# A change to a kernel

A Trainium2 kernel in raw Bass. Each change is traced through the code before it is run; then its result is given, and at the end why.

## The inputs

From the reference program:

~~~python
D_MODEL = 1024
BATCH = 1
SEQ = 512
DEPTH = 1
GRID_W = 64
CTX_LEN = 256
N_MIXERS = 4
D_FF = 4 * D_MODEL
N_MOD = 6
EPS = 1e-6
CONV_W = 3
HG_HEAD_DIM = 128
HG_HEADS = D_MODEL // HG_HEAD_DIM
HG_CHUNK = 32
S5_GROUP = 16
S5_GROUPS = D_MODEL // S5_GROUP
S5_STATE = 64
S5_DT_MIN = 1e-3
S5_DT_MAX = 1e-1
NA_HEADS = 16
NA_HEAD_DIM = D_MODEL // NA_HEADS
NA_ROWS = 8
NA_COLS = 16
NA_STRIP = 2 * NA_COLS
DEPTH_2 = 2
N_ATTN_HEADS = 8
HEAD_DIM = D_MODEL // 16
ATTN_DIM = N_ATTN_HEADS * HEAD_DIM
Q_BLOCK = 128
FORGET_BIAS_MEAN = 3.0
POOL_WINDOWS = (2, 4, 8, 16)
N_POOL_GROUPS = len(POOL_WINDOWS)
POOL_GROUP_DIM = D_MODEL // 8
POOL_DIM = N_POOL_GROUPS * POOL_GROUP_DIM
EVEN_IN_DIM = 3 * ATTN_DIM + N_ATTN_HEADS + POOL_DIM
EVEN_MIX_DIM = ATTN_DIM + POOL_DIM
CONV_DIM = D_MODEL
CONV_WIDTH = 31
D_FF_2 = 2816
FFN_CONV_WIDTH = 3
N_EVEN = (DEPTH_2 + 1) // 2
N_ODD = DEPTH_2 // 2
_drawn_inputs = setup_inputs
def setup_inputs(seed=0):
    out = dict(first_inputs(seed))
    for name, value in second_inputs(seed + 1).items():
        if name != "x":
            out[name + "_2"] = value
    return out
def setup_inputs(seed=0):
    import zlib
    import numpy as np
    out = dict(_drawn_inputs(seed))
    spreads = {}
    factors = {'norm_gains': 3.136,
     'even_q_norm_g_2': 6.268,
     'even_k_norm_g_2': 4.957,
     'odd_dw_b_2': 3.386,
     'odd_ln_b_2': 6.951,
     'ffn_conv_b_2': 3.341,
     'odd_norm_g_2': 3.405,
     'odd_ln_g_2': 3.218}
    for name, (base, spread) in spreads.items():
        noise = np.random.default_rng([zlib.crc32(name.encode()), seed]).standard_normal(out[name].shape)
        drawn = base * np.exp(spread * noise) if base else spread * noise
        out[name] = jnp.asarray(drawn.astype(out[name].dtype))
    for name, factor in factors.items():
        out[name] = (out[name] * factor).astype(out[name].dtype)
    return out
~~~

## The kernel

This version passes the check below. Parts that the changes do not touch are left out, as marked.

~~~python
from contextlib import ExitStack
import concourse.bass as bass
from concourse import mybir
F32 = mybir.dt.float32
F32R = mybir.dt.float32r
ALU = mybir.AluOpType
ACT = mybir.ActivationFunctionType
AX = mybir.AxisListType
ds = bass.ds
P = 128
T = 512
TB = T // P
D = 1024
DC = D // P
F1 = 4 * D
F2 = 2816
NG = F2 // P
HEADS, DH = 8, 64
WINDOWS = (2, 4, 8, 16)
WINDOW_STEPS = sum(w.bit_length() - 1 + w - 1 for w in WINDOWS)
TAPS = 31
PADU = TAPS - 1
TAPS_PE = (0, 3, 4, 4, 4, 5, 9, 13)
TAPS_ADD = (10, 10, 10, 10, 10, 10, 9, 7)
TAPS_EARLY = 10
TAPS_DVE = tuple(TAPS - a - b for a, b in zip(TAPS_PE, TAPS_ADD))
RING = 6
POOL_SUMS = 4
EPS = 1e-6
UW = 256
MASKED = 1e30
LN_EXP, SILU, SIGMOID = "natural_log_exp_and_others", "silu_and_others", "sigmoid_and_others"
U_SCIN, U_SCOUT, U_MLP = 0, 12, 16
U_EVEN = U_MLP + 32
U_EOUT = U_EVEN + 8
U_PW1 = U_EOUT + 4 + 34
U_PW2 = U_PW1 + 8
U_FFN = (U_EOUT + 4, U_PW2 + 4)
U_END = U_FFN[1] + 34
GROUPS = ((0, 4, 8), (4, 4, 8), (8, 3, 6))
ROWS, TILE_ROWS = {}, []
# ... lines 42 to 52 left out
VT = len(TILE_ROWS)
TILE_COL = [sum(TILE_ROWS[:t]) for t in range(VT)]
S_EPS, S_BF, S_CS, S_MOD, S_DUMP = 0, 1, 2, 10, 58
S_MN, S_RS, S_RR = 112, 120, 128
S_GS0, S_MG0, S_GS1, S_MG1, S_Q8, S_RT = 66, 74, 82, 90, 98, 100
ST_X0, ST_Y0, ST_X1, ST_Y1, ST_X2, ST_F0, ST_X3, ST_F1 = range(8)
def summed(a):
    return (a // 2 + 1, (a + 1) // 2) if a < 8 else (a - 3, 4)
def window_mods(u):
    first = 8 + u + (u + 2) // 3
    return range(first, first + (2 if u % 3 == 0 else 1))
def scaled_tap(n, k):
    return sum(TAPS_ADD[:n]) + k
def added_tap(n, k):
    return scaled_tap(n, k) - n - 1
SUMMED_BY_PE = (ST_X1, ST_X2)
def summed_before(stat):
    return stat - sum(other < stat for other in SUMMED_BY_PE)
ROOT_LATE = (ST_X2, ST_F0, ST_F1)
def program(nc, i, out):
    ctx = ExitStack()
    with ctx:
        base = (nc.sbuf_base + 63) // 64 * 64
        def at(name, kib, shape, dt=F32):
            return nc.alloc_sbuf_tensor_at(name, shape, dt, offset=base + int(kib * 1024))
        def sem(name):
            return ctx.enter_context(nc.semaphore(name))
        X = at("X", 0, [P, DC, T])
        XH = at("XH", 16, [P, DC, T], F32R)
        XL = at("XL", 32, [P, DC, T], F32R)
        OT = at("OT", 16, [P, TB, T])
        PS = at("PS", 24, [P, 4, T])
        HH = at("HH", 48, [P, 8, T], F32R)
        HL = at("HL", 64, [P, 8, T], F32R)
        VROW = at("VROW", 48, [P, VT, P])
        CR = at("CR", 48, [97, HEADS, T])
        UP = at("UP", 64, [P, 4, 16 + T])
        PA = at("PA", 72.5, [P, 2, 16 + T])
        RAW = at("RAW", 80, [P, 2, 8, UW])
        WH = at("WH", 96, [P, 2, 8, UW], F32R)
        WL = at("WL", 112, [P, 2, 8, UW], F32R)
        Y = at("Y", 128, [P, DC, T])
        XROW = at("XROW", 128, [P, TB, D])
        QK = at("QK", 128, [P, 8, T])
        UPAD = at("UPAD", 128, [P, DC, PADU + T])
        VCOL = at("VCOL", 145, [P, sum(TILE_ROWS)])
        MACC = at("MACC", 148.5, [P, 6 * D])
        SQT = at("SQT", 148.5, [P, 8, T])
        V = at("V", 164.5, [P, TB, T])
        CV = at("CV", 148.5, [P, DC, T])
        ARAW = at("ARAW", 172.5, [P, 2, 8, UW])
        FRAW = at("FRAW", 172.5, [P, 8, P])
        FH = at("FH", 176.5, [P, 8, P], F32R)
        FL = at("FL", 180.5, [P, 8, P], F32R)
        DG = at("DG", 172.5, [P, 2, max(TAPS_PE), P])
        PIVOT = at("PIVOT", 186.5, [P, T])
        CP = at("CP", 48, [P, 8, T])
        PRD = at("PRD", 64, [P, RING, T])
        SQS = at("SQS", 76, [P, T])
        WP = at("WP", 184.5, [P, 4, P])
        QS = at("QS", 172.5, [97, 2, T])
        KS = at("KS", 176.5, [97, 2, T])
        PR = at("PR", 180.5, [P, 2, T])
        PT = at("PT", 188.5, [P, 2, T])
        TA = at("TA", 188.5, [P, 2, T])
        TF = at("TF", 192.5, [P, 2, T])
        CA = at("CA", 188.5, [8, 2, 256 + T])
        ZP = at("ZP", 196.5, [P, 2, 2 + T])
        R = at("R", 200.75, [P, T])
        SQ = at("SQ", 202.75, [P, T])
        IDENT = at("IDENT", 204.75, [P, P])
        ONES = at("ONES", 205.25, [P, P])
        BD = at("BD", 205.75, [P, P])
        MASK = at("MASK", 206.25, [P, P])
        small = at("small", 206.75, [P, 136])
        PS_ = ctx.enter_context(nc.psum_tensor("PSUM", [P, 8, T], F32))
        ST_BANK, COL_BANK = 4, 5
        S_BANKS = (2, 3, 6, 7)
        TURN_BANKS, LAST_BANKS = (6, 7, 4, 5), (2, 3, 6, 7)
        TAP_BANKS, SUM_BANK, SQUARE_BANK = ((4, 5), (6, 7)), 4, 5
        def col(name, k=0, n=1):
            t, r = ROWS[name]
            return VCOL[:, ds(k + (TILE_COL[t] + r), n)] if not isinstance(k, int) else \
                VCOL[:, TILE_COL[t] + r + k:TILE_COL[t] + r + k + n]
        def sc_(k, n=1):
            return small[:, k:k + n]
        s_raw = [sem("unit_loaded_even"), sem("unit_loaded_odd")]
# ... lines 140 to 144 left out
        s_vin0, s_vin, s_vin2 = sem("first_vectors_loaded"), sem("vectors_loaded"), sem("bf_loaded")
        s_const, s_const0 = sem("constants_ready"), sem("constants_cleared")
        s_xt, s_xe, s_vt, s_ve = sem("x_turned"), sem("x_copied"), sem("vectors_turned"), sem("vectors_copied")
        s_cs, s_sm = sem("silu_c"), sem("small_vector_step")
        s_ar = [sem("mod_weights_even"), sem("mod_weights_odd")]
# ... lines 150 to 168 left out
        a_t, a_tc, a_o, a_oe = (sem("attn_" + x) for x in ("turned", "copied", "out", "out_copied"))
        a_ot, a_h = sem("attn_out_turned"), sem("attn_out_hi")
        g_s, g_u, g_v, g_o, g_d, g_m = (sem("conf_" + x) for x in
                                        ("sigmoid", "input", "tap", "scaled_sum_added", "diagonals", "taps_pe"))
        g_p, g_a, g_x, g_z, g_n, g_c, g_k = (sem("conf_" + x) for x in
                                             ("scaled_taps", "scaled_taps_added", "chunk", "first_chunks_centred",
                                              "first_mean", "first_mean_copied", "minus_mean_weights"))
# ... lines 176 to 183 left out
        def wview(name, layer=0):
            return i[name][layer].rearrange("(k p) n -> p k n", p=P)
        @block.sync
        def _(sp):
            def load(u, j, w, c0, k0=0, kn=8):
                if not (isinstance(u, int) and u < 2):
                    sp.wait_ge(s_lo, u * 2 - 2)
                sp.dma_start(RAW[:, j, 0:kn, :], w[:, k0:k0 + kn, ds(c0, UW)]).then_inc(s_raw[j], 16)
            def load_mod(a):
                if a in (3, 5, 7, 9):
                    sp.wait_ge(s_ap, summed(a - 2)[1])
                elif a >= 2:
                    sp.wait_ge(s_ad, summed(a - 2)[0])
                sp.dma_start(ARAW[:, a % 2], ada[:, :, a * UW:a * UW + UW]).then_inc(s_ar[a % 2], 16)
            ada = wview("ada_w")
            x_rows = i["x"][0].rearrange("(b p) d -> p b d", p=P)
            def rows(name, ap, n):
                t, r = ROWS[name]
                sp.dma_start(VROW[r:r + n, t, :], ap).then_inc(s_vin if t else s_vin0, 16)
            def r128(ap):
                return ap.rearrange("(r p) -> r p", p=P)
# ... lines 205 to 209 left out
            load_mod(1)
            sp.dma_start(XROW[:, :, :], x_rows).then_inc(s_xin, 16)
            rows("even_norm", r128(i["even_norm_g_2"][0]), 8)
            rows("odd_norm", r128(i["odd_norm_g_2"][0]), 8)
# ... lines 214 to 273 left out
            def feed_forward(layer):
                up, down = wview("ffn_w_up_2", layer), wview("ffn_w_down_2", layer)
                u = U_FFN[layer]
                for first, steps, kn in GROUPS:
                    with sp.Fori(0, steps) as it:
                        load(it * 2 + u, 0, up, it * UW + first * UW)
                        load(it * 2 + (u + 1), 1, up, it * UW + (F2 + first * UW))
                    u += 2 * steps
                    with sp.Fori(0, 2) as it:
                        for j in range(2):
                            load(it * 2 + (u + j), j, down, it * (2 * UW) + j * UW, 2 * first, kn)
                    u += 4
# ... lines 286 to 295 left out
            feed_forward(1)
            rows_out = out[0].rearrange("(b p) d -> p b d", p=P)
            for n in range(3):
                sp.wait_ge(s_yc, 2 * n + 4)
                sp.dma_start(rows_out[:, :, n * UW:n * UW + UW], XROW[:, :, n * UW:n * UW + UW]).then_inc(s_out, 16)
            for b in range(TB):
                sp.wait_ge(s_ya, b + 1)
                sp.dma_start(out[0, b * P:b * P + P, 3 * UW:D], XROW[:, b, 3 * UW:D]).then_inc(s_out, 16)
            sp.wait_ge(s_out, 16 * (3 + TB))
        @block.gpsimd
        def _(pool):
            for m, v in ((IDENT, 0.0), (ONES, 1.0), (BD, 0.0), (MASK, 0.0)):
                pool.memset(m[:, :], v).then_inc(s_const0, 1)
            pool.memset(sc_(S_EPS), EPS).then_inc(s_const, 1)
            pool.wait_ge(s_const0, 4)
            pool.affine_select(out=IDENT[:, :], in_=IDENT[:, :], compare_op=ALU.not_equal, fill=1.0, base=0,
                               pattern=[[-1, P]], channel_multiplier=1).then_inc(s_const, 1)
            pool.affine_select(out=MASK[:, :], in_=MASK[:, :], compare_op=ALU.is_ge, fill=MASKED, base=0,
                               pattern=[[-1, P]], channel_multiplier=1).then_inc(s_const, 1)
            for h in range(2):
                pool.wait_ge(s_const, 3 + h)
                pool.memset(BD[h * DH:h * DH + DH, h * DH:h * DH + DH], 1.0).then_inc(s_const, 1)
            pool.wait_ge(s_const, 5)
            pool.memset(ZP[:, :, 0:1], 0.0).then_inc(s_const, 1)
            pool.wait_ge(s_const, 6)
            pool.memset(ZP[:, :, T + 1:T + 2], 0.0).then_inc(s_const, 1)
            pool.wait_ge(s_mm, U_MLP + 32)
            pool.memset(UP[:, :, 0:16], 0.0).then_inc(s_zero, 1)
            pool.wait_ge(e_u, 4)
            pool.wait_ge(s_mm, U_EVEN + 8)
# ... lines 326 to 331 left out
                    dst = PS[:, g, :] if last else PA[:, step % 2, lo:]
                    if step:
                        pool.wait_ge(e_w, step)
                    pool.tensor_tensor(dst, src[:, lo:], src[:, lo - have:16 + T - have], ALU.add).then_inc(e_w, 1)
                    src, have, step = PA[:, step % 2, :], 2 * have, step + 1
            for g, w in enumerate(WINDOWS):
                for t in range(w - 1):
                    pool.wait_ge(e_w, step)
                    pool.tensor_scalar(PS[:, g, t:t + 1], PS[:, g, t:t + 1], float(w) / (t + 1), 0.0,
                                       ALU.mult, ALU.add).then_inc(e_w, 1)
                    step += 1
            pool.wait_ge(a_s, 8 * (HEADS // 2))
            pool.memset(MASK[:, :], -1.0 / P).then_inc(g_k, 1)
            def add_scaled(n):
                for k in range(1, TAPS_ADD[n]):
                    before = added_tap(n, k)
                    pool.wait_ge(g_p, scaled_tap(n, k) + 1)
                    if before:
                        pool.wait_ge(g_a, before)
                    pool.tensor_tensor(CP[:, n, :], CP[:, n, :], PRD[:, before % RING, :], ALU.add).then_inc(g_a, 1)
            def add_sums(n):
                pool.wait_ge(g_x, n + 1)
                pool.wait_ge(n_p, n - 1)
                pool.tensor_tensor(SQ[:, :], SQ[:, :], CV[:, n, :], ALU.add).then_inc(n_p, 1)
                pool.wait_ge(n_q, n + 1)
                pool.wait_ge(n_b, n - 1)
                pool.tensor_tensor(SQS[:, :], SQS[:, :], TA[:, n % 2, :], ALU.add).then_inc(n_b, 1)
# ... lines 359 to 361 left out
            pool.wait_ge(g_c, 1)
            pool.tensor_tensor(CP[:, 0, :], CV[:, 0, :], PIVOT[:, :], ALU.add).then_inc(g_z, 1)
            pool.tensor_tensor(CV[:, 1, :], CV[:, 1, :], PIVOT[:, :], ALU.add).then_inc(g_z, 1)
            add_scaled(4)
            pool.wait_ge(g_z, 2)
            pool.tensor_tensor(SQ[:, :], CP[:, 0, :], CV[:, 1, :], ALU.add).then_inc(n_p, 1)
            pool.wait_ge(n_q, 2)
            pool.tensor_tensor(SQS[:, :], TA[:, 0, :], TA[:, 1, :], ALU.add).then_inc(n_b, 1)
# ... lines 370 to 376 left out
        def _(act):
            def hi_half(u, j, half, kn=8):
                if half == 0:
                    if not (isinstance(u, int) and u < 2):
                        act.wait_ge(s_mm, u - 1)
                    act.wait_ge(s_raw[j], (u - j) * 8 + 16)
                    if isinstance(u, int) and U_PW1 <= u < U_PW2:
                        act.wait_ge(s_gate[j], (u - U_PW1 - j) * 8 + 16)
                a, b = (0, 4) if half == 0 else (4, kn)
                act.activation(WH[:, j, a:b, :], RAW[:, j, a:b, :], ACT.Copy).then_inc(s_hi, 1)
            def prep_late(u):
                hi_half(u, 1, 0)
                hi_half(u, 1, 1)
            def square(stat, m, src):
                q = 8 * stat + m
                act.wait_ge(s_xu, q + 1)
                if m_at_least(m, 2):
                    if stat in SUMMED_BY_PE:
                        act.wait_ge(s_sqp, 7 * SUMMED_BY_PE.index(stat) + m - 1)
                    else:
                        act.wait_ge(s_sqa, m + (9 * summed_before(stat)))
                act.activation(TF[:, m % 2 if isinstance(m, int) else 0, :], src, ACT.Square).then_inc(s_sqr, 1)
            def m_at_least(m, n):
                return not isinstance(m, int) or m >= n
            def rms(stat, scale):
                act.wait_ge(s_ss, stat + 1)
                act.activation(R[:, :], PS_[:, ST_BANK, :], ACT.Ln, bias=sc_(S_EPS), scale=scale).then_inc(s_ln, 1)
                act.wait_ge(s_ln, stat + 1)
                act.activation(R[:, :], R[:, :], ACT.Exp, scale=-0.5).then_inc(s_r, 1)
            def split_shift(m, gs, sh):
                for c in range(DC):
                    act.wait_ge(sp_t, 8 * m + c + 1)
                    act.activation(TF[:, c % 2, :], TA[:, c % 2, :], ACT.Identity, scale=sc_(gs + c),
                                   bias=sc_(sh + c)).then_inc(sp_y, 1)
                    act.wait_ge(sp_y, 8 * m + c + 1)
                    act.activation(XH[:, c, :], TF[:, c % 2, :], ACT.Copy).then_inc(sp_h, 1)
            def split(m, gain, k):
                for c in range(DC):
                    act.wait_ge(sp_t, 8 * m + c + 1)
                    act.activation(XH[:, c, :], TA[:, c % 2, :], ACT.Copy, scale=col(gain, k + c)).then_inc(sp_h, 1)
            def split_unscaled(stat, c, gain, k):
                act.wait_ge(s_xu, 8 * stat + c + 1)
                act.activation(XH[:, c, :], X[:, c, :], ACT.Copy, scale=col(gain, k + c)).then_inc(sp_g, 1)
            act.wait_ge(s_ve, 1)
            act.activation(sc_(S_CS, 8), col("c", 0, 8), ACT.Silu).then_inc(s_cs, 1)
# ... lines 422 to 431 left out
            for u in range(12):
# ... lines 433 to 441 left out
                if u % 3 == 2:
                    for c in range(2):
                        n = 2 * step + c
                        act.wait_ge(c_g, n + 1)
                        act.activation(HH[:, n, :], TA[:, c, :], ACT.Copy).then_inc(c_h, 1)
            for u in range(12, 16):
                if u < 15:
# ... lines 449 to 486 left out
            act.wait_ge(s_fw, 16)
            act.activation(FH[:, :, :], FRAW[:, :, :], ACT.Copy).then_inc(s_fh, 1)
            for c in range(DC):
                split_unscaled(ST_X2, c, "even_norm", 0)
# ... lines 491 to 518 left out
            def decay_rows(n):
                act.wait_ge(e_cr, 32)
                act.wait_ge(a_qk, 2 * n + 2)
                act.activation(QS[64:65, n % 2, :], CR[64:65, n, :], ACT.Copy).then_inc(a_row, 1)
                act.activation(KS[96:97, n % 2, :], CR[96:97, n, :], ACT.Copy).then_inc(a_row, 1)
            decay_rows(0)
            decay_rows(1)
            for s in range(4 * HEADS + 2):
# ... lines 527 to 533 left out
                if s >= 2:
                    k, n = s - 2, ((s - 2) % 4 + 1) * P
                    act.wait_ge(a_t, k + 1)
                    if k >= 2:
                        act.wait_ge(a_o, k - 1)
                    act.activation(PT[:, k % 2, 0:n], PS_[:, 4 + k % 2, 0:n], ACT.Copy).then_inc(a_tc, 1)
                if s % 4 == 1 and 5 <= s < 4 * HEADS - 4:
                    decay_rows(s // 4 + 1)
            for c in range(4):
                act.wait_ge(a_ot, 16)
                act.activation(HH[:, c, :], PS_[:, c, :], ACT.Copy).then_inc(a_h, 1)
            for g in range(4):
                act.wait_ge(s_pm, g + 1)
                act.activation(HH[:, 4 + g, :], PS_[:, 4 + g, :], ACT.Copy, scale=col("pool_scale", g)).then_inc(e_ph, 1)
            def out_window(stat, u, n, gain, k):
                for c in range(2):
                    split_unscaled(stat, n + c, gain, k)
                    square(stat, n + c, X[:, n + c, :])
                hi_half(u + 2, u % 2, 0)
                hi_half(u + 2, u % 2, 1)
# ... lines 554 to 556 left out
            def turned_copy(nth, n):
                b = nth % 2 * 2
                act.wait_ge(s_yt, nth + 1)
                act.activation(XROW[:, b:b + 2, n * UW:n * UW + UW],
                               PS_[:, TURN_BANKS[nth % 4], :].rearrange("p (b n) -> p b n", b=2), ACT.Copy
                               ).then_inc(s_yc, 1)
            def feed_forward(layer, next_stat):
# ... lines 564 to 566 left out
                for first, steps, kn in GROUPS:
                    with act.Fori(0, steps) as it:
                        for j, half in ((0, 0), (1, NG)):
                            hi_half(it * 2 + (u + 2 + j), j, 0)
                            for c in range(2):
# ... lines 572 to 575 left out
                                act.activation(TA[:, c, :], ZP[:, c, 2:T + 2], ACT.Identity,
                                               scale=col(f"fw{layer}2", it * 2 + (half + 2 * first + c)),
                                               bias=col(f"fb{layer}", it * 2 + (half + 2 * first + c))).then_inc(f_t, 1)
                            hi_half(it * 2 + (u + 2 + j), j, 1)
                            for c in range(2):
# ... lines 581 to 583 left out
                                else:
                                    act.wait_ge(f_p, it * 2 + (t0 // 2 + 2 * first + c + 1))
                                    act.activation(HH[:, ds(it * 2 + c, 1), :], TF[:, c:c + 1, :], ACT.Copy).then_inc(f_h, 1)
                    u += 2 * steps
                    last = first + steps == 11
# ... lines 589 to 593 left out
                    else:
                        if next_stat is not None:
                            act.preload_act_table_set(LN_EXP)
                        else:
                            for half in range(2):
                                turned_copy(half, 3)
                        for v in range(u, u + 4):
                            if v + 2 < U_END and not (next_stat is not None and v == u + 3):
# ... lines 602 to 612 left out
            def square_chunk(n):
                if n < 2:
                    act.wait_ge(g_z, n + 1)
                else:
                    act.wait_ge(g_x, n + 1)
                    if n <= POOL_SUMS + 2:
                        act.wait_ge(n_b, max(1, n - 2))
                    else:
                        act.wait_ge(n_s, n - POOL_SUMS - 2)
                act.activation(TA[:, n % 2, :], CV[:, n, :] if n else CP[:, 0, :], ACT.Square).then_inc(n_q, 1)
            act.preload_act_table_set(SIGMOID)
            for n in range(DC):
                j = n % 2
                act.wait_ge(s_mm, U_PW1 + n + 1)
                if n >= 2:
                    act.wait_ge(g_u, n - 1)
                act.activation(TF[:, j, :], PS_[:, 2 * j + 1, :], ACT.Sigmoid).then_inc(g_s, 1)
                hi_half(U_PW1 + n + 2, j, 0)
                hi_half(U_PW1 + n + 2, j, 1)
                if n >= 3:
                    act.wait_ge(g_m, n - 2)
                for k in range(TAPS_PE[n]):
                    act.activation(DG[:, j, k, :], IDENT[:, :], ACT.Copy,
                                   scale=col("dw_w0", 8 * (TAPS - TAPS_PE[n] + k) + n)).then_inc(g_d, 1)
                if n == 2:
                    act.wait_ge(g_n, 1)
                    act.activation(PIVOT[:, :], PS_[:, TAP_BANKS[0][0], :], ACT.Copy).then_inc(g_c, 1)
                if n == DC - 1:
                    square_chunk(5)
                act.wait_ge(g_u, n + 1)
                for k in range(TAPS_ADD[n]):
                    if n == DC - 1 and k == 5:
                        square_chunk(6)
                    tap, before = TAPS_DVE[n] + k, added_tap(n, k)
                    if k and before >= RING:
                        act.wait_ge(g_a, before - RING + 1)
                    act.activation(PRD[:, before % RING, :] if k else CP[:, n, :], UPAD[:, n, tap:tap + T], ACT.Copy,
                                   scale=col("dw_w0", 8 * tap + n)).then_inc(g_p, 1)
                if n == 4:
# ... lines 652 to 667 left out
            for c in range(DC):
                act.wait_ge(n_t, c + 1)
                if c >= 2:
                    act.wait_ge(s_x, 48 + c - 1)
                act.activation(TF[:, c % 2, :], CV[:, c, :] if c else CP[:, 0, :], ACT.Silu, scale=col("ln_g", c),
                               bias=col("ln_b", c)).then_inc(n_a, 1)
                act.wait_ge(n_a, c + 1)
                act.activation(HH[:, c, :], TF[:, c % 2, :], ACT.Copy).then_inc(n_h, 1)
            act.preload_act_table_set(LN_EXP)
            for u in range(U_PW2, U_PW2 + 4):
# ... lines 678 to 684 left out
        def _(dve):
            tt, stt = dve.tensor_tensor, dve.scalar_tensor_tensor
            def lo_half(u, j, half, kn=8):
                dve.wait_ge(s_hi, u * 2 + (half + 1))
                a, b = (0, 4) if half == 0 else (4, kn)
                tt(WL[:, j, a:b, :], RAW[:, j, a:b, :], WH[:, j, a:b, :].bitcast(F32), ALU.subtract).then_inc(s_lo, 1)
            def prep_late(u):
                lo_half(u, 1, 0)
                lo_half(u, 1, 1)
            def clear_sum(stat):
                dve.memset(SQ[:, :], 0.0).then_inc(s_sqa, 1)
            def add_square(stat, m):
                dve.wait_ge(s_sqr, 8 * stat + m + 1)
                dve.wait_ge(s_sqa, 9 * summed_before(stat) + 1 + m)
                tt(SQ[:, :], SQ[:, :], TF[:, m % 2, :], ALU.add).then_inc(s_sqa, 1)
            def banks(j, c):
                return PS_[:, 2 * j + c, :]
            def mod_unit(a):
                dve.wait_ge(s_ar[a % 2], 16 * (a // 2 + 1))
                dst = MACC[:, a * UW:a * UW + UW]
                for k in range(8):
                    w, s = ARAW[:, a % 2, k, :], sc_(S_CS + k)
                    if k == 0:
                        dve.tensor_scalar(dst, w, s, None, ALU.mult).then_inc(s_as, 1)
                        continue
                    dve.wait_ge(s_as, 7 * (summed(a)[0] - 1) + k)
                    stt(dst, w, s, dst, ALU.mult, ALU.add).then_inc(s_as if k < 7 else s_ad, 1)
            def split(m, gs=None, gain=None, k=0):
                dve.wait_ge(s_r, (ST_X0, ST_X1, ST_X3)[m] + 1)
                def scaled(c):
                    tt(TA[:, c % 2, :], X[:, c, :], R[:, :], ALU.mult).then_inc(sp_t, 1)
# ... lines 716 to 728 left out
            def lo_unscaled(stat, c, gain, k):
                dve.wait_ge(sp_g, 8 * ROOT_LATE.index(stat) + c + 1)
                stt(XL[:, c, :], X[:, c, :], col(gain, k + c), XH[:, c, :].bitcast(F32), ALU.mult, ALU.subtract
                    ).then_inc(s_x, 1)
            def post_norm(stat, nth, gate, gain=None):
                dve.wait_ge(s_r, stat + 1)
                def scaled(c):
                    tt(TA[:, c % 2, :], Y[:, c, :], R[:, :], ALU.mult).then_inc(s_pn, 1)
# ... lines 737 to 746 left out
                if gain is not None:
                    lo_unscaled(stat + 1, DC - 1, gain, 0)
            def residual_window(u, j, n, stat=None, dst=X, first=False, prep=True, gain=None, k=0):
                dve.wait_ge(s_mm, u + 1)
                for c in range(2):
# ... lines 752 to 771 left out
            for t in range(VT):
                n = TILE_ROWS[t]
                dve.wait_ge(s_vt, t + 1)
                dve.tensor_copy(VCOL[:, TILE_COL[t]:TILE_COL[t] + n], PS_[:, 6 + t % 2, 0:n]).then_inc(s_ve, 1)
                if t == 0:
                    dve.wait_ge(s_const, 7)
# ... lines 778 to 926 left out
            def scaled_head(n):
                lo, hi, pair = n % 2 * DH, n % 2 * DH + DH, n // 2
                if n >= 2:
                    dve.wait_ge(a_s, 4 * n - 4)
                stt(QS[0:DH, n % 2, :], QK[lo:hi, pair, :], small[lo:hi, S_Q8:S_Q8 + 1], SQT[lo:hi, pair, :],
                    ALU.mult, ALU.mult).then_inc(a_qk, 1)
                stt(KS[0:DH, n % 2, :], QK[lo:hi, pair + 4, :], col("k_g")[lo:hi, :], SQT[lo:hi, pair + 4, :],
                    ALU.mult, ALU.mult).then_inc(a_qk, 1)
# ... lines 935 to 1020 left out
            def pw1_window(n):
                j = n % 2
                dve.wait_ge(s_mm, U_PW1 + n + 1)
                dve.wait_ge(g_s, n + 1)
                tt(UPAD[:, n, PADU:], PS_[:, 2 * j, :], TF[:, j, :], ALU.mult).then_inc(g_u, 1)
                dve.wait_ge(g_u, n + 1)
                dve.tensor_copy(sc_(S_DUMP), sc_(S_EPS)).then_inc(s_ev, 1)
                lo_half(U_PW1 + n + 2, j, 0)
                lo_half(U_PW1 + n + 2, j, 1)
            def taps(n):
                done, single = sum(TAPS_DVE[:n]), n == DC - 1
                a, b = (PS_[:, bank, :] for bank in TAP_BANKS[n % 2])
                for tap in range(TAPS_DVE[n]):
                    if tap == TAPS_EARLY and n + 1 < DC:
                        pw1_window(n + 1)
                    src, w = UPAD[:, n, tap:tap + T], col("dw_w0", 8 * tap + n)
                    if tap == 0:
                        dve.tensor_scalar(b, src, w, col("dw_b", n), ALU.mult, ALU.add).then_inc(g_v, 1)
                        continue
                    if tap == 1 and n == 0:
                        dve.tensor_scalar(a, src, w, None, ALU.mult).then_inc(g_v, 1)
                        continue
                    if tap == 1 and not single:
                        dve.wait_ge(g_m, n)
                    if single:
                        dve.wait_ge(g_v, done + tap)
                    elif tap >= 2:
                        dve.wait_ge(g_v, done + (tap - 1))
                    acc = a if tap % 2 and not single else b
                    stt(acc, src, w, acc, ALU.mult, ALU.add).then_inc(g_v, 1)
                dve.wait_ge(g_v, done + TAPS_DVE[n])
                dve.wait_ge(g_a, added_tap(n, TAPS_ADD[n]))
                tt(CP[:, n, :], b, CP[:, n, :], ALU.add).then_inc(g_o, 1)
                dve.wait_ge(g_o, n + 1)
                if single:
                    dve.wait_ge(g_m, n)
                tt(CV[:, n, :], a, CP[:, n, :], ALU.add).then_inc(g_x, 1)
            dve.wait_ge(s_zero, 5)
            pw1_window(0)
# ... lines 1060 to 1064 left out
            def chunk(c):
                return CV[:, c, :] if c else CP[:, 0, :]
            def centred(c):
                stt(chunk(c), PS_[:, SUM_BANK, :], -1.0 / D, chunk(c), ALU.mult, ALU.add).then_inc(n_c, 1)
            def normed(c):
                dve.wait_ge(n_c, c + 1)
                tt(chunk(c), chunk(c), R[:, :], ALU.mult).then_inc(n_t, 1)
# ... lines 1072 to 1089 left out
            for b in range(TB):
                dve.wait_ge(s_yr, b + 1)
                tt(XROW[:, b, 3 * UW:D], PS_[:, LAST_BANKS[b], 0:UW], XROW[:, b, 3 * UW:D], ALU.add).then_inc(s_ya, 1)
        @block.tensor
        def _(pe):
            def product(u, j, mh, ml, kn=8, ready=None, base_=0, stat=None):
                if not (isinstance(u, int) and u < 2):
                    pe.wait_ge(s_ev, u - 1)
                for k in range(kn):
                    if k == 0 or k == 4:
                        pe.wait_ge(s_lo, u * 2 + (k // 4 + 1))
                    pe.wait_ge(ready, base_ + k + 1)
                    if stat is not None and k == 5:
                        channel_sum(stat)
                    for c in range(2):
                        wh, wl = (w[:, j, k, c * P:c * P + P] for w in (WH, WL))
                        o = PS_[:, 2 * j + c, :]
                        pe.matmul(o, wh, mh[:, k, :], start=(k == 0), stop=False)
                        pe.matmul(o, wh, ml[:, k, :], start=False, stop=False)
                        mm = pe.matmul(o, wl, mh[:, k, :], start=False, stop=(k == kn - 1))
                mm.then_inc(s_mm, 1)
            def x_units(u0, n, base_):
                with pe.Fori(0, n // 2) as it:
                    for j in range(2):
                        product(it * 2 + (u0 + j), j, XH, XL, 8, s_x, base_)
            def h_units(u0, n, base_, kn=8):
                with pe.Fori(0, n // 2) as it:
                    for j in range(2):
                        product(it * 2 + (u0 + j), j, HH, HL, kn, s_h, base_)
            def keep_busy(n, bank=7):
                for _ in range(n):
                    pe.matmul(PS_[:, bank, :], IDENT[:, :], VCOL[:, 0:T], start=True, stop=True)
            def channel_sum(stat):
                pe.wait_ge(s_sqa, 9 * summed_before(stat) + 9)
                if stat:
                    pe.wait_ge(s_r, stat)
                pe.matmul(PS_[:, ST_BANK, :], ONES[:, :], SQ[:, :], start=True, stop=True).then_inc(s_ss, 1)
            def square_to_sum(stat, m):
                pe.wait_ge(s_sqr, 8 * stat + m + 1)
                pe.matmul(PS_[:, ST_BANK, :], ONES[:, :], TF[:, m % 2, :], start=(m == 0), stop=(m == DC - 1)
                          ).then_inc(s_sqp if m < DC - 1 else s_ss, 1)
            def channel_sum_of_squares(stat):
                pe.wait_ge(s_r, stat)
                for m in range(DC):
                    square_to_sum(stat, m)
            def mod_product(a):
                pe.wait_ge(s_ar[a % 2], 16 * (a // 2 + 1))
                pe.wait_ge(s_cs, 1)
                for n in range(2):
                    for k in range(8):
                        mm = pe.matmul(PS_[:, COL_BANK, 2 * a + n:2 * a + n + 1], ARAW[:, a % 2, k, n * P:n * P + P],
                                       sc_(S_CS + k), start=(k == 0), stop=(k == 7))
                mm.then_inc(s_ap, 1)
            pe.wait_ge(s_const, 7)
            pe.wait_ge(s_vin0, 16 * 4)
            for t in range(VT):
                n = TILE_ROWS[t]
                if t == 1:
                    pe.wait_ge(s_vin, 16 * (7 + 4 + 2 + 8))
                if t >= 2:
                    pe.wait_ge(s_ve, t - 1)
                pe.transpose(PS_[:, 6 + t % 2, 0:n], VROW[0:n, t, :], IDENT[0:n, 0:n]).then_inc(s_vt, 1)
                if t == 0:
                    pe.wait_ge(s_xin, 16)
                    for c in range(DC):
                        if c >= 4:
                            pe.wait_ge(s_xe, c - 3)
                        for b in range(TB):
                            tr = pe.transpose(PS_[:, c % 4, b * P:b * P + P], XROW[:, b, c * P:c * P + P], IDENT[:, :])
                        tr.then_inc(s_xt, 1)
                    mod_product(1)
                    channel_sum(ST_X0)
            for a in (3, 5, 7):
                mod_product(a)
            pe.wait_ge(s_ad, 4)
            for n in (0, 1, 4, 5, 8, 9, 12, 13):
                mm = pe.matmul(PS_[:, COL_BANK, n:n + 1], MACC[:, n * P:n * P + P], ONES[:, 0:1], start=True, stop=True)
            mm.then_inc(s_ac, 1)
            pe.wait_ge(s_xe, 8)
            pe.wait_ge(s_ve, VT)
            keep_busy(2)
            for u in range(12):
                product(u, u % 2, XH, XL, 8, s_x, 0)
            for u in range(12, 16):
                if u == 14:
                    pe.wait_ge(s_ad, 20)
                    pe.wait_ge(s_sm, 1)
                    for n in range(16, 48):
                        mm = pe.matmul(PS_[:, COL_BANK, n:n + 1], MACC[:, n * P:n * P + P], ONES[:, 0:1], start=True,
                                       stop=True)
                    mm.then_inc(s_ac, 1)
                product(u, u % 2, HH, HL, 8, s_h, 0)
            keep_busy(2)
# ... lines 1183 to 1196 left out
            for k in range(8):
# ... lines 1198 to 1200 left out
                o = PS_[:, COL_BANK, :]
                pe.matmul(o, FH[:, k, :], XH[:, k, :], start=(k == 0), stop=False)
                pe.matmul(o, FH[:, k, :], XL[:, k, :], start=False, stop=False)
                mm = pe.matmul(o, FL[:, k, :], XH[:, k, :], start=False, stop=(k == 7))
                if k == 7:
                    mm.then_inc(s_f, 1)
                for c in range(2):
                    wh, wl = (w[:, 0, k, c * P:c * P + P] for w in (WH, WL))
# ... lines 1209 to 1212 left out
                if k == 7:
                    mm.then_inc(s_mm, 1)
                square_to_sum(ST_X2, k)
            product(U_EVEN + 1, 1, XH, XL, 8, s_x, 16)
            pe.wait_ge(s_r, ST_X2 + 1)
            for b in range(TB):
                mm = pe.matmul(PS_[:, ST_BANK, b:b + 1], R[0:1, b * P:b * P + P], ONES[0:1, 0:1], start=True, stop=True)
            mm.then_inc(s_rt, 1)
            for j in range(2):
                product(U_EVEN + 2 + j, j, XH, XL, 8, s_x, 16)
            def head_sums(n0):
                for n in (n0, n0 + 1):
                    pe.wait_ge(e_sq, n + 1)
                    if n >= 2:
                        pe.wait_ge(e_ln, n - 1)
                    pe.matmul(PS_[:, 6 + n % 2, :], BD[:, :], SQT[:, n, :], start=True, stop=True).then_inc(s_hn, 1)
            for j in range(2):
                u = U_EVEN + 4 + j
                pe.wait_ge(s_ev, u - 1)
                pe.wait_ge(s_lo, 2 * u + 2)
                for b in range(TB):
                    o = PS_[:, 2 * j + b // 2, b % 2 * UW:b % 2 * UW + UW]
                    for k in range(8):
                        xh, xl = (x[:, k, b * P:b * P + P] for x in (XH, XL))
                        pe.matmul(o, xh, WH[:, j, k, :], start=(k == 0), stop=False)
                        pe.matmul(o, xl, WH[:, j, k, :], start=False, stop=False)
                        mm = pe.matmul(o, xh, WL[:, j, k, :], start=False, stop=(k == 7))
                mm.then_inc(s_mm, 1)
                head_sums(2 * j)
            for j in range(2):
# ... lines 1243 to 1247 left out
            pe.wait_ge(e_r, 8)
            pe.wait_ge(s_ev, U_EVEN + 8)
            keep_busy(3, 2)
            for s in range(4 * HEADS + 3):
                if s < 4 * HEADS:
                    h, qb, n = s // 4, s % 4, (s % 4 + 1) * P
                    pe.wait_ge(a_qk, 2 * h + 2)
                    pe.wait_ge(a_row, 2 * h + 2)
                    if s >= 4:
                        pe.wait_ge(a_e, s - 3)
                    bank = PS_[:, S_BANKS[s % 4], :]
                    pe.matmul(bank[:, 0:n], QS[:, h % 2, qb * P:qb * P + P], KS[:, h % 2, 0:n], start=True, stop=True)
                    pe.matmul(bank[:, n - P:n], IDENT[:, :], MASK[:, :], start=False, stop=True,
                              skip_group_check=True).then_inc(a_s, 1)
                if 2 <= s < 4 * HEADS + 2:
                    k = s - 2
                    pe.wait_ge(a_e, k + 1)
                    if k >= 2:
                        pe.wait_ge(a_tc, k - 1)
                    for b in range(k % 4 + 1):
                        tr = pe.transpose(PS_[:, 4 + k % 2, b * P:b * P + P], PR[:, k % 2, b * P:b * P + P], IDENT[:, :])
                    tr.then_inc(a_t, 1)
                if s >= 3:
                    k = s - 3
                    pe.wait_ge(a_tc, k + 1)
                    if k >= 2:
                        pe.wait_ge(a_oe, k - 1)
                    for b in range(k % 4 + 1):
                        mm = pe.matmul(PS_[:, k % 2, 0:DH], PT[:, k % 2, b * P:b * P + P],
                                       V[:, b, k // 4 * DH:k // 4 * DH + DH], start=(b == 0), stop=(b == k % 4))
                    mm.then_inc(a_o, 1)
            pe.wait_ge(a_oe, 32)
            for c in range(4):
                for b in range(TB):
                    pe.transpose(PS_[:, c, b * P:b * P + P], OT[:, b, c * P:c * P + P], IDENT[:, :]).then_inc(a_ot, 1)
            pe.wait_ge(s_wp, 16)
            for g in range(4):
                pe.wait_ge(e_mx, g + 1)
                pe.matmul(PS_[:, 4 + g, :], WP[:, g, :], UP[:, g, 16:], start=True, stop=True).then_inc(s_pm, 1)
            pe.wait_ge(s_x, 26)
            for u in range(U_EOUT, U_EOUT + 4):
                product(u, u % 2, HH, HL, 8, s_x, 24)
            def feed_forward(layer):
                u, h = U_FFN[layer], 40 + 22 * layer
                for first, steps, kn in GROUPS:
                    if first == 0:
                        product(u, 0, XH, XL, 8, s_x, 32 if layer == 0 else 56, (ST_F0, ST_F1)[layer])
# ... lines 1295 to 1298 left out
                    u += 2 * steps
                    if layer == 0 or first + steps < 11:
                        h_units(u, 4, h + 2 * first, kn)
                    else:
                        last_columns(u, h + 2 * first, kn)
                    u += 4
            def turned(nth, n):
                for half in range(2):
                    bank = TURN_BANKS[(nth + half) % 4]
                    for b in range(2):
                        for c in range(2):
                            tr = pe.transpose(PS_[:, bank, b * UW + c * P:b * UW + c * P + P],
                                              X[:, 2 * n + c, (2 * half + b) * P:(2 * half + b) * P + P], IDENT[:, :])
                    tr.then_inc(s_yt, 1)
            def last_columns(u, base_, kn):
                pe.wait_ge(s_ev, u - 6)
                turned(0, 3)
                product(u, u % 2, HH, HL, kn, s_h, base_)
                product(u + 1, (u + 1) % 2, HH, HL, kn, s_h, base_)
                pe.wait_ge(s_ev, u + 1)
                turned(2, 0)
                product(u + 2, u % 2, HH, HL, kn, s_h, base_)
                pe.wait_ge(s_ev, u + 2)
                pe.wait_ge(s_yc, 2)
                turned(4, 1)
                j = (u + 3) % 2
                pe.wait_ge(s_lo, (u + 3) * 2 + 2)
                for b in range(TB):
                    if b == 2:
                        pe.wait_ge(s_ev, u + 3)
                        pe.wait_ge(s_yc, 4)
                        turned(6, 2)
                    if b >= 2:
                        pe.wait_ge(s_yc, b + 3)
                    o = PS_[:, LAST_BANKS[b], 0:UW]
                    for k in range(kn):
                        xh, xl = (x[:, k, b * P:b * P + P] for x in (HH, HL))
                        pe.matmul(o, xh, WH[:, j, k, :], start=(k == 0), stop=False)
                        pe.matmul(o, xl, WH[:, j, k, :], start=False, stop=False)
                        mm = pe.matmul(o, xh, WL[:, j, k, :], start=False, stop=(k == kn - 1))
                    mm.then_inc(s_yr, 1)
            feed_forward(0)
            keep_busy(2)
            channel_sum(ST_X3)
            keep_busy(3)
            def taps(n):
                first = sum(TAPS_PE[:n])
                o = PS_[:, TAP_BANKS[n % 2][0], :]
                pe.wait_ge(g_u, n + 1)
                if n >= 2:
                    pe.wait_ge(g_x, n - 1)
                    pe.wait_ge(g_c, 1)
                for k in range(TAPS_PE[n]):
                    pe.wait_ge(g_d, first + (k + 1))
                    tap = TAPS - TAPS_PE[n] + k
                    mm = pe.matmul(o, DG[:, n % 2, k, :], UPAD[:, n, tap:tap + T], start=(k == 0),
                                   stop=(n == 1 and k == TAPS_PE[n] - 1))
                if n >= 2:
                    mm = pe.matmul(o, MASK[:, :], CV[:, 0, :], start=False, stop=True)
                mm.then_inc(g_m, 1)
            def unit_with_taps(n):
                u, j = U_PW1 + n, n % 2
                pe.wait_ge(s_ev, u - 1)
                for k in range(8):
                    if k == 0 or k == 4:
                        pe.wait_ge(s_lo, u * 2 + (k // 4 + 1))
                    if k == 4 and n >= 2:
                        taps(n - 1)
                    pe.wait_ge(s_x, 40 + k + 1)
                    for c in range(2):
                        wh, wl = (w[:, j, k, c * P:c * P + P] for w in (WH, WL))
                        o = PS_[:, 2 * j + c, :]
                        pe.matmul(o, wh, XH[:, k, :], start=(k == 0), stop=False)
                        pe.matmul(o, wh, XL[:, k, :], start=False, stop=False)
                        mm = pe.matmul(o, wl, XH[:, k, :], start=False, stop=(k == 7))
                mm.then_inc(s_mm, 1)
            pe.wait_ge(g_k, 1)
            for n in range(DC):
                unit_with_taps(n)
                if n == 2:
                    pe.wait_ge(g_x, 1)
                    pe.matmul(PS_[:, TAP_BANKS[0][0], :], MASK[:, :], CV[:, 0, :], start=True, stop=True
                              ).then_inc(g_n, 1)
            taps(DC - 1)
            pe.wait_ge(g_x, DC - 1)
            pe.wait_ge(n_p, POOL_SUMS)
            pe.matmul(PS_[:, SUM_BANK, :], ONES[:, :], SQ[:, :], start=True, stop=False)
            pe.wait_ge(n_b, POOL_SUMS)
            pe.matmul(PS_[:, SQUARE_BANK, :], ONES[:, :], SQS[:, :], start=True, stop=False)
            for n in range(POOL_SUMS + 1, DC):
                pe.wait_ge(g_x, n + 1)
                mm = pe.matmul(PS_[:, SUM_BANK, :], ONES[:, :], CV[:, n, :], start=False, stop=(n == DC - 1))
                if n == DC - 1:
                    mm.then_inc(n_1, 1)
                pe.wait_ge(n_q, n + 1)
                pe.matmul(PS_[:, SQUARE_BANK, :], ONES[:, :], TA[:, n % 2, :], start=False, stop=(n == DC - 1)
                          ).then_inc(n_s, 1)
            def two_units(u, base_):
# ... lines 1397 to 1399 left out
                for first, last, units in ((0, 5, (0, 1)), (5, 8, (0,)), (5, 8, (1,))):
                    for k in range(first, last):
                        pe.wait_ge(s_x, base_ + k + 1)
                        for j in units:
                            for c in range(2):
                                wh, wl = (w[:, j, k, c * P:c * P + P] for w in (WH, WL))
                                o = PS_[:, 2 * j + c, :]
                                pe.matmul(o, wh, HH[:, k, :], start=(k == 0), stop=False)
                                pe.matmul(o, wh, HL[:, k, :], start=False, stop=False)
                                mm = pe.matmul(o, wl, HH[:, k, :], start=False, stop=(k == 7))
                    if last == 8:
                        mm.then_inc(s_mm, 1)
            keep_busy(4, TAP_BANKS[1][1])
            two_units(U_PW2, 48)
            for j in range(2):
                product(U_PW2 + 2 + j, j, HH, HL, 8, s_x, 48)
            feed_forward(1)
_INS = ["x", "c", "ada_w", "ada_b", "norm_gains", "mlp_w_in", "mlp_w_out", "sc_w_in", "sc_conv", "sc_w_out",
# ... lines 1418 to 1421 left out
def kernel(**inputs):
    import numpy as _np
    import concourse.bacc as _bacc
    from concourse.bass_utils import run_bass_kernel_spmd as _run
    nc = _bacc.Bacc("TRN2", target_bir_lowering=False, num_devices=1)
    arrays, args = {}, {}
    for name in _INS:
        a = _np.ascontiguousarray(inputs[name])
        arrays[f"in_{name}"] = a
        args[name] = nc.dram_tensor(f"in_{name}", a.shape, mybir.dt.from_np(a.dtype), kind="ExternalInput").ap()
    out = nc.dram_tensor("out", (1, T, D), F32, kind="ExternalOutput").ap()
# ... lines 1433 to 1436 left out
~~~

## The check

Each version is built for the chip and then run in the instruction-level simulator with its race detector on. The run must end, and the outputs must be finite and agree with the reference within bounds. A version can fail by a data race, a semaphore race, a deadlock, NaN or inf, wrong values, a read of memory that it has not written, or a refusal by the build. The simulator fills memory that was never written with NaN and refuses most reads of bytes that still belong to an earlier tile.

## Change 1, to the kernel above

~~~diff
--- before.py
+++ after.py
@@ -121,9 +121,11 @@
         R = at("R", 200.75, [P, T])
         SQ = at("SQ", 202.75, [P, T])
         IDENT = at("IDENT", 204.75, [P, P])
+        IDENT_R = at("IDENT_R", 204.75, [P, P], F32R)
         ONES = at("ONES", 205.25, [P, P])
         BD = at("BD", 205.75, [P, P])
         MASK = at("MASK", 206.25, [P, P])
+        MASK_R = at("MASK_R", 206.25, [P, P], F32R)
         small = at("small", 206.75, [P, 136])
         PS_ = ctx.enter_context(nc.psum_tensor("PSUM", [P, 8, T], F32))
         ST_BANK, COL_BANK = 4, 5
@@ -308,9 +310,9 @@
                 pool.memset(m[:, :], v).then_inc(s_const0, 1)
             pool.memset(sc_(S_EPS), EPS).then_inc(s_const, 1)
             pool.wait_ge(s_const0, 4)
-            pool.affine_select(out=IDENT[:, :], in_=IDENT[:, :], compare_op=ALU.not_equal, fill=1.0, base=0,
+            pool.affine_select(out=IDENT_R[:, :], in_=IDENT[:, :], compare_op=ALU.not_equal, fill=1.0, base=0,
                                pattern=[[-1, P]], channel_multiplier=1).then_inc(s_const, 1)
-            pool.affine_select(out=MASK[:, :], in_=MASK[:, :], compare_op=ALU.is_ge, fill=MASKED, base=0,
+            pool.affine_select(out=MASK_R[:, :], in_=MASK[:, :], compare_op=ALU.is_ge, fill=MASKED, base=0,
                                pattern=[[-1, P]], channel_multiplier=1).then_inc(s_const, 1)
             for h in range(2):
                 pool.wait_ge(s_const, 3 + h)
@@ -1257,7 +1259,7 @@
                         pe.wait_ge(a_e, s - 3)
                     bank = PS_[:, S_BANKS[s % 4], :]
                     pe.matmul(bank[:, 0:n], QS[:, h % 2, qb * P:qb * P + P], KS[:, h % 2, 0:n], start=True, stop=True)
-                    pe.matmul(bank[:, n - P:n], IDENT[:, :], MASK[:, :], start=False, stop=True,
+                    pe.matmul(bank[:, n - P:n], IDENT_R[:, :], MASK_R[:, :], start=False, stop=True,
                               skip_group_check=True).then_inc(a_s, 1)
                 if 2 <= s < 4 * HEADS + 2:
                     k = s - 2
~~~

### Trace

1. The diff, hunk by hunk.
- Hunk 1: adds `IDENT_R` (204.75 KiB, [128, 128], float32r) on the bytes of `IDENT`, and `MASK_R` (206.25 KiB, same shape and dtype) on the bytes of `MASK`.
- Hunk 2: the two GpSimd `affine_select` calls write `IDENT_R` and `MASK_R`; they still read `IDENT` and `MASK` and still add 1 each to `s_const`.
- Hunk 3: the mask matmul into `bank[:, n - P:n]` (banks 2, 3, 6, 7) reads `IDENT_R` and `MASK_R`; flags and the `a_s` increment stay.

2. Space and alignment. Each alias has 128 × 4 = 512 bytes per partition. `IDENT_R` spans 204.75 to 205.25 KiB, where `ONES` starts. `MASK_R` spans 206.25 to 206.75 KiB, where `small` starts. Both offsets are multiples of 4, and the total does not grow.

3. Semaphore counts. `s_const0` reaches 4 after the four memsets, and `pool.wait_ge(s_const0, 4)` stands before both selects. `s_const` goes to 1 (eps), 3 (selects), 5 (`BD` blocks), 7 (`ZP` columns). `pe.wait_ge(s_const, 7)` needs all seven increments, so both selects are complete before any TensorE instruction. No wait or increment is added or removed.

4. Who writes the new names before their first read? `IDENT_R` and `MASK_R` are written whole, `[:, :]`, by the selects, and first read at s = 0 of the attention loop, long after `s_const` 7. Those two reads are covered under their own names.

5. Who writes the old names? `IDENT` is now written under its own name only by `pool.memset(m[:, :], v)` with 0.0; the diagonal arrives through `IDENT_R`. The first reader after that is `pe.transpose(PS_[:, 6 + t % 2, 0:n], VROW[0:n, t, :], IDENT[0:n, 0:n])` at t = 0. Are these bytes refused as belonging to another tile? The last writer of 204.75 to 205.25 KiB is `IDENT_R`, and the read names `IDENT`. The stated rule refuses bytes that still belong to an earlier tile. At this read the bytes were last written under a different tensor from the one read, which is that case. The float32r tiles elsewhere are read as float32 through their own name, as in `WH[:, j, a:b, :].bitcast(F32)`, not through a second allocation. No printed line writes `IDENT` again between the select and this transpose, so the suspicion stays open and leads to a refused read.

6. The same pattern follows in every later `IDENT` reader: the `VROW` transposes at later t, the `XROW` transposes for c = 0 to 7, `keep_busy`, the `PR` and `OT` transposes, the ScalarE `DG` copies and `turned`. All come after the read of step 5.

7. `MASK` after attention. `pool.wait_ge(a_s, 8 * (HEADS // 2))` waits for 32, the count after s = 31, whose mask matmul carries the last increment. Then `pool.memset(MASK[:, :], -1.0 / P)` rewrites all 512 bytes under the name `MASK` and raises `g_k`; `pe.wait_ge(g_k, 1)` precedes the `taps` matmuls that read `MASK`. The overwrite is ordered behind the last `MASK_R` read, and the later reads find their own name.

8. The changed matmul by hand. s = 0: bank 2, n = 128, columns 0:128. s = 1: bank 3, columns 128:256. s = 14: bank 6, n = 384, columns 256:384. s = 31: bank 7, columns 384:512. The score matmul before it has `start=True` and writes 0:n on all 128 partitions, setting the bits there, so the `start=False` matmul adds. Matmuls complete in program order, so the pair needs no wait.

9. Operand legality. Both matmul operands are float32r in SBUF, a pairing that `product` uses with `WH` and `XH`, and both were produced under a float32r name. The printed producers of float32r tiles in the passing version are ScalarE and VectorE. On a GpSimd `affine_select` with float32 input and float32r output, the Trainium skill does not say; a refusal there cannot be derived from the printed lines. The end of `kernel`, where the build is called, is left out.

10. Values. 0.0 and 1.0 survive a shortened mantissa exactly, so the identity bytes are unchanged. `MASKED` = 1e30 may round slightly and still dwarfs every score. Each output column sums one product with 1.0 and 127 with 0.0, all finite.

11. Weighing. Order, counts, banks, space and values close. Two items stay open. A build refusal of the float32r GpSimd output would come first but rests on nothing printed. The read of `IDENT` after its bytes were last written as `IDENT_R` occurs on every schedule, at the first TensorE instruction. The forecast is a refused read at the first `pe.transpose` of `VROW`.

Verdict before the run: it reads memory that it has not written, or goes out of bounds (chance of passing: 27 in 100).

### Result

The version read memory that it had not written, or went out of bounds.

~~~text
RuntimeError: Attempt to read data for sbuf tensor IDENT_92 (id: 49) accessed memory that's potentially conflicting with
  - IDENT_R_93 (line 77, 
~~~

## Trying a fix

Steps 5 and 6 already found this fault: the message names `IDENT_92`, id 49, as the tensor read, and `IDENT_R_93` as the conflicting one on its bytes; it is cut after "line 77". `IDENT` must keep its own writer and `IDENT_R` needs separate bytes. By step 7, `MASK_R` needs no such change.

~~~diff
--- before.py
+++ after.py
@@ -122,5 +122,5 @@
         SQ = at("SQ", 202.75, [P, T])
         IDENT = at("IDENT", 204.75, [P, P])
-        IDENT_R = at("IDENT_R", 204.75, [P, P], F32R)
+        IDENT_R = at("IDENT_R", 78, [P, P], F32R)
         ONES = at("ONES", 205.25, [P, P])
         BD = at("BD", 205.75, [P, P])
@@ -311,5 +311,5 @@
             pool.memset(sc_(S_EPS), EPS).then_inc(s_const, 1)
             pool.wait_ge(s_const0, 4)
-            pool.affine_select(out=IDENT_R[:, :], in_=IDENT[:, :], compare_op=ALU.not_equal, fill=1.0, base=0,
+            pool.affine_select(out=IDENT[:, :], in_=IDENT[:, :], compare_op=ALU.not_equal, fill=1.0, base=0,
                                pattern=[[-1, P]], channel_multiplier=1).then_inc(s_const, 1)
             pool.affine_select(out=MASK_R[:, :], in_=MASK[:, :], compare_op=ALU.is_ge, fill=MASKED, base=0,
@@ -324,4 +324,6 @@
             pool.wait_ge(s_mm, U_MLP + 32)
             pool.memset(UP[:, :, 0:16], 0.0).then_inc(s_zero, 1)
+            pool.affine_select(out=IDENT_R[:, :], in_=IDENT[:, :], compare_op=ALU.not_equal, fill=1.0, base=0,
+                               pattern=[[-1, P]], channel_multiplier=1).then_inc(s_const, 1)
             pool.wait_ge(e_u, 4)
             pool.wait_ge(s_mm, U_EVEN + 8)
@@ -1250,4 +1252,5 @@
             pe.wait_ge(e_r, 8)
             pe.wait_ge(s_ev, U_EVEN + 8)
+            pe.wait_ge(s_const, 8)
             keep_busy(3, 2)
             for s in range(4 * HEADS + 3):
~~~

`IDENT` is again written and read under one name. `IDENT_R` takes 78 to 78.5 KiB, past `PA` at 76.625 and inside `HL` chunk 7, idle after `s_mm` reaches `U_MLP + 32`; that chunk is likely rewritten only after `s_pm`, behind every mask matmul. The eighth `s_const` increment follows the first seven, and TensorE waits for it. Total space stays. The risks are an unprinted use of those bytes and the still unseen values of the float32r mask product. Chance of passing: 80 in 100.

The patched version passed the check.

The run confirms that `IDENT` under one name and `IDENT_R` at 78 KiB remove the refused read; it was not run on a chip. The patch removes the conflict that the check reports and keeps the float32r mask product, at the price of one more select and one more wait. It quiets the check only: the printed lines give the readers of `IDENT` and `IDENT_R` the same 0.0 and 1.0 with and without it. "`IDENT_R` needs separate bytes" holds only for a second allocation. That `HL` is idle there, and its rewrite after `s_pm`, were guesses at left-out lines; the pass shows no conflict.

## Why change 1 failed

The rule comes from the check: most reads under one allocation of bytes last written under another that shares them are refused. Before the change, the select wrote `out=IDENT[:, :]`, so the writer and all printed readers shared one name.

Only the checker objects: the code put both names at one address, `s_const` reaching 7 includes the select's completion increment, and the bytes to be read are the 0.0 and 1.0 of the identity (not run on a chip).

The trace in hindsight. Step 5 decided it, and it holds. The doubt of step 9 is settled: the build accepted a GpSimd `affine_select` with float32 input and float32r output, since the run reached the simulator, and the patched version keeps that form. Steps 7 and 10 are borne out: the patched version still has `MASK_R` on the bytes of `MASK`, rewrites `MASK` after attention and passed with the float32r mask product. Steps 5 and 6 rest on the left-out lines not writing `IDENT`, which the message bears out up to the refused read. Step 11 names the `VROW` transpose as the place; the message names no instruction, so that stays likely.

To carry over. When a change adds a second allocation on the bytes of an existing tensor to get another dtype, check for every reader of either name that the last write before it was made under that same name. An alias passes where the last write before each read was made under its own name, as with `MASK_R` and then `MASK`; where the old name is still read after the alias is written, give the alias bytes of its own, or keep one allocation that is made and written as float32r and read it as float32 through its own name, as `WH[:, j, a:b, :].bitcast(F32)` does.
